# A change to a kernel

A Trainium2 kernel in Tile for eight cores. Each change is traced through the code before it is run; then its result is given, and at the end why.

## The inputs

From the reference program:

~~~python
D_MODEL = 1024
BATCH = 1
SEQ = 256
DEPTH = 2
HEAD_DIM = 64
HEADS_PER_GROUP = 4
ATTN_GROUPS = ((128, 1), (512, 4), (2048, 16))
N_GROUPS = len(ATTN_GROUPS)
ATTN_HEADS = HEADS_PER_GROUP * N_GROUPS
QKV_W = ATTN_HEADS * HEAD_DIM
ATTN_OUT_W = HEADS_PER_GROUP * HEAD_DIM
CONV_W = D_MODEL
CONV_K = 31
D_FF = 2816
ROPE_THETA = 10000.0
EPS = 1e-6
N_BRANCH = 2
N_IN = 3 * QKV_W + 2 * CONV_W + N_BRANCH * D_MODEL
SPLITS = (QKV_W, 2 * QKV_W, 3 * QKV_W, 3 * QKV_W + 2 * CONV_W)
N_MOD = 9
NEG_INF = -1e30
kernel_name = "hybrid_dilated_attn_conformer_conv_macaron"
_drawn_inputs = setup_float32
def setup_float32(seed: int = 0) -> dict:
    key = jax.random.key(0)
    ks = jax.random.split(key, 20)
    f32 = jnp.float32
    nrm = lambda k, shape, scale: (jax.random.normal(k, shape, f32) * scale)
    return {
        "x": nrm(ks[0], (BATCH, SEQ, D_MODEL), 1.0),
        "c": nrm(ks[1], (BATCH, D_MODEL), 1.0),
        "ada_w": nrm(ks[2], (DEPTH, D_MODEL, N_MOD * D_MODEL), 0.5 * D_MODEL ** -0.5),
        "ada_b": nrm(ks[3], (DEPTH, N_MOD * D_MODEL), 0.02),
        "norm_g": 1.0 + nrm(ks[4], (DEPTH, 3, D_MODEL), 0.02),
        "ffn_wg": nrm(ks[5], (DEPTH, 2, D_MODEL, D_FF), D_MODEL ** -0.5),
        "ffn_wu": nrm(ks[6], (DEPTH, 2, D_MODEL, D_FF), D_MODEL ** -0.5),
        "ffn_wd": nrm(ks[7], (DEPTH, 2, D_FF, D_MODEL), D_FF ** -0.5),
        "w_in": nrm(ks[8], (DEPTH, D_MODEL, N_IN), D_MODEL ** -0.5),
        "attn_wo": nrm(ks[9], (DEPTH, ATTN_OUT_W, D_MODEL), ATTN_OUT_W ** -0.5),
        "conv_w": nrm(ks[10], (DEPTH, CONV_K, CONV_W), CONV_K ** -0.5),
        "conv_b": nrm(ks[11], (DEPTH, CONV_W), 0.02),
        "conv_ln_g": 1.0 + nrm(ks[12], (DEPTH, CONV_W), 0.02),
        "conv_ln_b": nrm(ks[13], (DEPTH, CONV_W), 0.02),
        "conv_wo": nrm(ks[14], (DEPTH, CONV_W, D_MODEL), CONV_W ** -0.5),
        "w_out": nrm(ks[15], (DEPTH, D_MODEL, D_MODEL), D_MODEL ** -0.5),
        "final_g": 1.0 + nrm(ks[16], (D_MODEL,), 0.02),
    }
def setup_float32(seed=0):
    import zlib
    import numpy as np
    out = dict(_drawn_inputs(seed))
    spreads = {}
    factors = {'ada_b': 2.75,
     'norm_g': 7.876,
     'conv_b': 29.986,
     'conv_ln_g': 57.306,
     'conv_ln_b': 51.159,
     'final_g': 8.21}
    for name, (base, spread) in spreads.items():
        noise = np.random.default_rng([zlib.crc32(name.encode()), seed]).standard_normal(out[name].shape)
        drawn = base * np.exp(spread * noise) if base else spread * noise
        out[name] = __import__('jax').numpy.asarray(drawn.astype(out[name].dtype))
    for name, factor in factors.items():
        out[name] = (out[name] * factor).astype(out[name].dtype)
    return out
def setup_inputs():
    return {k: jnp.asarray(v).astype(jnp.bfloat16) for k, v in setup_float32(0).items()}
~~~

## The kernel

This version passes the check below.

~~~python
from contextlib import ExitStack
import heapq
import numpy as np
import ml_dtypes
import concourse.bass as bass
from concourse import mybir
BF = mybir.dt.bfloat16
F32 = mybir.dt.float32
HF = mybir.dt.float16
I32 = mybir.dt.int32
ALU = mybir.AluOpType
ACTF = mybir.ActivationFunctionType
AX = mybir.AxisListType
RG = [list(range(8))]
DEPTH = 2
D = 1024
EPS = 1e-6
NCH = 2
PART_OF_GATE = (1, 3, 3)
PART_OF_NORM = (0, 2, 3)
ENGINES = ("pe", "dve", "act", "dma")
LAG = 6.0
FILL = 0.9
AHEAD = 1.0
LONG = 0.5
TC = 128
TL = 16
KT = 8
FW = [128, 128, 96]
MAGIC = 1595932672.0
RS0, RS1, RS2 = 3.1702726378772197, -2.6554011322111015, 0.663144764791419
class Order:
    def __init__(self, slots):
        self.heap, self.n, self.now, self.rank = [], 0, 0.0, {}
        self.free, self.at, self.parked, self.ready = {}, {}, {}, {}
        self.slots, self.taken, self.done, self.queue = slots, {}, {}, {}
    def push(self, t, chain, cmd):
        self.n += 1
        heapq.heappush(self.heap, (t, self.n, chain, cmd))
    def spawn(self, gen, wait=0.0, rank=1):
        self.push(self.now + wait, [gen, rank, 0.0], ("then",))
    def set(self, event):
        self.at[event] = self.now
        for chain in self.parked.pop(event, ()):
            self.push(self.now, chain, ("then",))
    def hold(self, eng, time):
        self.free[eng] = max(self.now, self.free.get(eng, 0.0)) + time
    def slot_free(self, tag):
        k = self.taken.get(tag, 0) - self.slots[tag]
        return k < 0 or k in self.done.setdefault(tag, set())
    def take(self, tag):
        k = self.taken.get(tag, 0)
        self.taken[tag] = k + 1
        return k
    def give(self, tag, k):
        self.done.setdefault(tag, set()).add(k)
        while self.queue.get(tag) and self.slot_free(tag):
            self.push(self.now, self.queue[tag].pop(0), ("got", self.take(tag)))
    def go_on(self, chain, value, end):
        try:
            cmd = chain[0].send(value)
        except StopIteration:
            return
        if cmd[0] in ENGINES:
            self.n += 1
            self.ready.setdefault(cmd[0], []).append((end, self.n, chain, cmd))
        else:
            self.push(end, chain, cmd)
    def next_start(self):
        best = None
        for eng, waiting in self.ready.items():
            if waiting:
                t = max(self.free.get(eng, 0.0), min(w[0] for w in waiting))
                if best is None or t < best[0]:
                    best = (t, eng)
        return best
    def run(self):
        while True:
            best = self.next_start()
            if self.heap and (best is None or self.heap[0][0] <= best[0]):
                self.now, _, chain, cmd = heapq.heappop(self.heap)
                if cmd[0] == "on" and cmd[1] not in self.at:
                    self.parked.setdefault(cmd[1], []).append(chain)
                elif cmd[0] == "slot":
                    if not self.queue.get(cmd[1]) and self.slot_free(cmd[1]):
                        self.go_on(chain, self.take(cmd[1]), self.now)
                    else:
                        self.queue.setdefault(cmd[1], []).append(chain)
                elif cmd[0] is None:
                    self.go_on(chain, None, self.now + cmd[1] + cmd[2])
                else:
                    self.go_on(chain, cmd[1] if cmd[0] == "got" else None, self.now)
            elif best is not None:
                self.now, eng = best
                def rank(w):
                    return self.rank.get(w[2][1], w[2][1]) + (w[3][3] if len(w[3]) > 3 else 0.0)
                w = min((w for w in self.ready[eng] if w[0] <= self.now), key=lambda w: (rank(w), w[0], w[1]))
                for u in self.ready[eng]:
                    if rank(u) < rank(w) and AHEAD * (u[0] - self.now) < self.now + w[3][1] - u[0]:
                        w = u
                self.now = max(self.now, w[0])
                self.ready[eng].remove(w)
                gap = self.now - self.free.get(eng, 0.0)
                if eng == "pe":
                    self.idle(gap)
                end = self.now + w[3][1]
                self.free[eng] = end
                self.go_on(w[2], gap, end + w[3][2])
            else:
                break
        assert not self.parked and not any(self.queue.values())
def input_shard_spec():
    A = ("core_a", "core_b", "hbm")
    return {
        "c": (None, A),
        "ada_w": (None, A, None),
        "ffn_wg": (None, None, None, A),
        "ffn_wu": (None, None, None, A),
        "ffn_wd": (None, None, A, None),
        "attn_wo": (None, None, A),
        "conv_w": (None, None, A),
        "conv_b": (None, A),
        "conv_ln_g": (None, A),
        "conv_ln_b": (None, A),
        "conv_wo": (None, None, A),
        "w_out": (None, A, None),
    }
def _consts():
    ident = np.eye(128, dtype=np.float32)
    pm = np.zeros((128, 128), np.float32)
    for h in range(2):
        for i in range(32):
            pm[h * 64 + 32 + i, h * 64 + i] = -1.0
            pm[h * 64 + i, h * 64 + 32 + i] = 1.0
    eps = np.zeros((128, 128), np.float32)
    hi = np.float32(ml_dtypes.bfloat16(D * EPS))
    eps[0], eps[1] = hi, D * EPS - hi
    cb = np.concatenate([ident, pm, eps], axis=1).astype(ml_dtypes.bfloat16)
    half = 32
    inv = 10000.0 ** (-(np.arange(half, dtype=np.float64) * 2.0 / 64))
    ang = np.arange(256)[None, :] * inv[:, None]
    cos = np.tile(np.cos(ang), (4, 1))
    sin = np.tile(np.sin(ang), (4, 1))
    rope = np.concatenate([cos, sin], axis=1).astype(np.float32)
    masks = np.zeros((3, 128, 384), np.float32)
    t = np.arange(256)
    for g, (w, d) in enumerate(((128, 1), (512, 4), (2048, 16))):
        dt = t[:, None] - t[None, :]
        ok = (dt >= 0) & (dt % d == 0) & (dt // d <= w // d)
        m = np.where(ok, 0.0, -1e30)
        masks[g, :, 0:128] = m[0:128, 0:128]
        masks[g, :, 128:384] = m[128:256, :]
    return cb, rope, masks.astype(ml_dtypes.bfloat16)
def kernel(tc, ins, outs):
    nc = tc.nc
    pid = nc.partition_id()
    cb_np, rope_np, mask_np = _consts()
    cb_d = nc.inline_tensor(cb_np, name="k_cb")
    rope_d = nc.inline_tensor(rope_np, name="k_rope")
    mask_d = nc.inline_tensor(mask_np, name="k_mask")
    out = outs[0]
    cnt = [0]
    with ExitStack() as ctx, tc.sbuf_pool(name="wts", bufs=1) as wp, tc.sbuf_pool(name="work", bufs=2) as sp, \
            tc.psum_pool(name="ps", bufs=1) as ps:
        def nm(p):
            cnt[0] += 1
            return f"{p}_{cnt[0]}"
        def W(tag, shape, dt=BF, bufs=1):
            return wp.tile(shape, dt, name=nm(tag), tag=tag, bufs=bufs)
        def S(tag, shape, dt=HF, bufs=1):
            return sp.tile(shape, dt, name=nm(tag), tag=tag, bufs=bufs)
        PB = {"A": 4, "D": 2, "M": 2}
        def P(tag, shape, dt=F32):
            return ps.tile(shape, dt, name=nm("ps" + tag), tag="ps" + tag, bufs=PB[tag])
        hist = []
        nout = [3]
        def small(o, i):
            nc.scalar.dma_start(out=o, in_=i)
        def load2(o, i, axis=1):
            n = o.shape[axis] // 2
            if nout[0] == 3:
                load(o, i)
            else:
                for h in (0, 1):
                    part = (slice(None),) * axis + (slice(h * n, (h + 1) * n),)
                    load(o[part], i[part])
        def load(o, i, paced=True):
            b = nc.sync.dma_start(out=o, in_=i)
            if paced:
                if len(hist) >= nout[0]:
                    tc.add_manual_dep(
                        b.ins, hist[-nout[0]].ins.name,
                        mybir.DependencyInfo(mybir.DependencyClass.Sync, mybir.DependencyReason.DATA),
                        reason="pace loads")
                hist.append(b)
            return b
        def free(o, i):
            load(o, i, paced=False)
        c_sb = S("c_sb", [128, 1], BF)
        small(c_sb[:], ins["c"].rearrange("o p -> p o"))
        cb = W("cb", [128, 384])
        small(cb[:], cb_d[:, :])
        ident = cb[:, 0:128]
        pm = cb[:, 128:256]
        epsr = cb[0:2, 256:384]
        xr = S("xr", [32, D], BF)
        t0 = S("t0", [128, 1], F32)
        nc.vector.memset(t0[:], 0.0)
        nc.scalar.activation(t0[:], t0[:], ACTF.Tanh)
        PARTS = ((0, 16), (16, 24), (24, 40), (40, 72))
        ada_t = {}
        def load_ada(l, part, n0, n1):
            lo, hi = PARTS[part][0] * 128, PARTS[part][1] * 128
            if (l, part) not in ada_t:
                ada_t[l, part] = W(f"ada{part}", [128, hi - lo])
            t = ada_t[l, part]
            for a in range(n0 * 128, n1 * 128, 1024):
                load2(t[:, a - lo:a - lo + 1024], ins["ada_w"][l, :, a:a + 1024])
        ffn_t = {}
        def load_gu(l, i):
            wg = W("wg", [128, KT, 352], bufs=3)
            wu = W("wu", [128, KT, 352], bufs=3)
            ffn_t[l, i] = [wg, wu, None]
            for t, n in ((wg, "ffn_wg"), (wu, "ffn_wu")):
                v = ins[n][l, i].rearrange("(k p) f -> p k f", p=128)
                for k0, k1 in ((0, 3), (3, 6), (6, 8)) if nout[0] == 3 else ((0, 2), (2, 4), (4, 6), (6, 8)):
                    load(t[:, k0:k1, :], v[:, k0:k1, :])
        def load_wd(l, i):
            wd = W("wd", [128, 3, D], bufs=3)
            ffn_t[l, i][2] = wd
            for k in range(2):
                load2(wd[:, k, :], ins["ffn_wd"][l, i, k * 128:(k + 1) * 128, :])
            load2(wd[0:96, 2, :], ins["ffn_wd"][l, i, 256:352, :])
        vec_t = {}
        def load_vec(l, q):
            va = S("vecA", [96, 128], BF, bufs=2)
            q(va[0:72, :], ins["ada_b"][l].rearrange("(t p) -> t p", p=128))
            q(va[72:96, :], ins["norm_g"][l].rearrange("i (t p) -> (i t) p", p=128))
            vec_t[l] = [va, None, None]
        def load_vec2(l):
            vb = S("vecB", [41, 128], BF, bufs=2)
            free(vb[0:31, :], ins["conv_w"][l])
            free(vb[31:32, :], ins["conv_ln_g"][l:l + 1, :])
            free(vb[32:33, :], ins["conv_ln_b"][l:l + 1, :])
            free(vb[33:41, :], ins["final_g"][:].rearrange("(t p) -> t p", p=128))
            br = S("vecC", [1, 128], BF, bufs=2)
            free(br[:], ins["conv_b"][l:l + 1, :])
            vec_t[l][1:] = [vb, br]
        mix_t = {}
        hsel = pid % 6
        def load_mix(l):
            w = ins["w_in"][l]
            d = {}
            for n, off in (("q", hsel * 128), ("k", 768 + hsel * 128),
                           ("g", 3328 + pid * 128), ("a", 2304 + pid * 128), ("v", 1536 + hsel * 128),
                           ("ga", 4352 + pid * 128), ("gc", 5376 + pid * 128)):
                t = W("wi_" + n, [128, KT, 128], bufs=2)
                for h in range(2):
                    load2(t[:, 4 * h:4 * h + 4], w[h * 512:(h + 1) * 512, bass.ds(off, 128)].rearrange("(k p) f -> p k f", p=128))
                d[n] = t
            t = W("cwo", [128, 8, 128], bufs=2)
            for h in range(2):
                load2(t[:, 4 * h:4 * h + 4], ins["conv_wo"][l, h * 512:(h + 1) * 512, :].rearrange("(r p) f -> p r f", p=128))
            d["cwo"] = t
            t = W("awo", [128, 2, 128], bufs=2)
            load(t[:], ins["attn_wo"][l].rearrange("(r p) f -> p r f", p=128))
            d["awo"] = t
            t = W("wout", [128, D], bufs=2)
            load2(t[:], ins["w_out"][l])
            d["wout"] = t
            mix_t[l] = d
        ones_bf = W("ones_bf", [128, 128])
        nc.vector.memset(ones_bf[:], 1.0)
        ident_h = W("ident_h", [128, 128], HF)
        nc.vector.tensor_copy(ident_h[:], ident)
        wrm = W("wrm", [128, 512], HF)
        nc.vector.memset(wrm[:], 0.5)
        qzs = []
        for c in range(NCH):
            t = W(f"qz{c}", [128, 2, TC], HF)
            nc.vector.memset(t[:], 0.0)
            qzs.append(t)
        recv = {}
        for c in range(NCH):
            recv["h", c] = S(f"hT{c}", [128, 8, KT, TL])
            recv["r", c] = S(f"rcv{c}", [128, 8, KT, TL])
            recv["s", c] = S(f"sT{c}", [128, 8, TC])
            recv["x", c] = recv["s", c]
            recv["o", c] = S(f"oT{c}", [128, 8, TC])
            recv["st", c] = S(f"ste{c}", [128, 8, 2], F32)
            recv["ml", c] = S(f"mle{c}", [128, 8, 4], F32)
            recv["f", c] = S(f"fo{c}", [128, KT, 128], BF)
        for p, (n0, n1) in enumerate(PARTS):
            recv["ada", p] = S(f"ade{p}", [128, 8, n1 - n0], F32)
        NSEM = 2 * len(PARTS) + DEPTH * NCH * 10 + NCH
        cc = ctx.enter_context(tc.collective(
            replica_groups=RG, shared_outs=[t[:] for k, t in recv.items() if k[0] != "x"], sems=NSEM))
        used = [0]
        def exchange(key, i, **pat):
            o = recv[key][:]
            if key[0] == "x":
                o = o.rearrange("p r (k t) -> p r k t", t=TL)
            sem = cc.sems[used[0]]
            used[0] += 1
            inc = cc.remote_dma_broadcast_einops(o, i, remote_sem=sem, **pat)
            cc.wait_inc(sem, inc, acquire=[o])
            return recv[key]
        for c in range(NCH):
            free(xr[c * TL:(c + 1) * TL, :], ins["x"][0, bass.ds(pid * TL + c * TC, TL), :])
        load_ada(0, 0, 0, 16)
        load_vec(0, small)
        load_gu(0, 0)
        load_ada(0, 1, 16, 24)
        load_wd(0, 0)
        load_vec2(0)
        load_ada(0, 2, 24, 40)
        rope = W("rope", [128, 512], F32)
        load(rope[:], rope_d[:, :])
        masks = W("masks", [128, 384])
        load(masks[:], mask_d[bass.ds(hsel // 2, 1)].rearrange("o p f -> (o p) f"))
        load_mix(0)
        nout[0] = 4
        load_ada(0, 3, 40, 72)
        load_gu(0, 1)
        load_wd(0, 1)
        load_vec(1, free)
        load_vec2(1)
        load_ada(1, 0, 0, 16)
        load_ada(1, 1, 16, 24)
        load_ada(1, 2, 24, 40)
        load_ada(1, 3, 40, 72)
        load_gu(1, 0)
        load_wd(1, 0)
        load_mix(1)
        load_gu(1, 1)
        load_wd(1, 1)
        par = nc.vector.partition_id() % 2
        ET = mybir.EngineType
        ctx.enter_context(tc.manual_schedule(engines={ET.PE, ET.DVE, ET.Activation, ET.Pool}))
        ct = S("ct", [128, 1], F32)
        nc.scalar.activation(ct[:], c_sb[:], ACTF.Tanh, scale=0.5)
        c2 = S("c2", [128, 1], F32)
        nc.vector.tensor_scalar(c2[:], c_sb[:], 0.5, None, ALU.mult)
        sc = W("sc", [128, 1], HF)
        nc.vector.scalar_tensor_tensor(sc[:], ct[:], 1.0, c2[:], ALU.add, ALU.mult)
        V, A_, T = nc.vector, nc.scalar, nc.tensor
        HOP = 0.13
        MM = 0.067
        SEND = ("dma", 0.95, 0.65)
        TINY = ("dma", 0.3, 0.45)
        FIRST = 2.5
        GEN = 0.5
        od = Order(PB)
        xs, mod, vA, vB, diag, st = {}, {}, {}, {}, {}, {}
        def bc_t(v):
            return v.unsqueeze(2).to_broadcast([128, KT, TL])
        def warm(gap):
            n = min(int((gap - 0.35) * FILL / 0.27), 12)
            if n > 0 and od.now > 5.0 and od.slot_free("A") and not od.queue.get("A"):
                k = od.take("A")
                t = P("A", [128, 512])
                for _ in range(n):
                    T.matmul(t[:], lhsT=ident_h[:], rhs=wrm[:], start=True, stop=True)
                od.give("A", k)
        od.idle = warm
        for c in range(NCH):
            od.rank["c", c] = 1
        def rsqrt(v, n, tag):
            yield ("dve", 0.08, HOP)
            y0 = S(tag + "y0", [128, n], I32)
            V.tensor_scalar(y0[:], v.bitcast(I32), -0.5, MAGIC, ALU.mult, ALU.add)
            y = y0[:].bitcast(F32)
            yield ("dve", 0.08, HOP)
            t = S(tag + "t", [128, n], F32)
            V.tensor_tensor(t[:], y, v, ALU.mult)
            yield ("dve", 0.08, HOP)
            a = S(tag + "a", [128, n], F32)
            V.tensor_tensor(a[:], t[:], y, ALU.mult)
            yield ("dve", 0.08, HOP)
            b = S(tag + "b", [128, n], F32)
            V.scalar_tensor_tensor(b[:], a[:], RS1, a[:], ALU.add, ALU.mult)
            yield ("dve", 0.08, HOP)
            z = S(tag + "z", [128, n], F32)
            V.scalar_tensor_tensor(z[:], b[:], RS0, y, ALU.add, ALU.mult)
            return z[:]
        def ada(l, part, early=None):
            n0, n1 = PARTS[part]
            n = n1 - n0
            k = yield ("slot", "A")
            yield ("pe", 0.026 * n, HOP)
            pt = P("A", [128, n])
            w = ada_t[l, part]
            for t in range(n):
                T.matmul(pt[:, t:t + 1], lhsT=w[:, t * 128:(t + 1) * 128], rhs=sc[:], start=True, stop=True)
            yield ("dve", 0.1, HOP)
            loc = S(f"adl{part}", [128, n], F32)
            V.tensor_copy(loc[:], pt[:])
            od.give("A", k)
            yield (None, 0.0, GEN)
            yield TINY
            exchange(("ada", part), loc[:], repeat="R p f -> S p R f")
            yield ("on", ("vA", l))
            yield ("dve", 0.3, HOP)
            red = S(f"adr{part}", [128, n], F32)
            V.tensor_reduce(red[:], recv["ada", part][:].rearrange("p r t -> p t r"), AX.X, ALU.add)
            yield ("dve", 0.1, HOP)
            m = S(f"mod{part}", [128, n], F32, bufs=2)
            V.tensor_tensor(m[:], red[:], vA[l][:, n0:n1], ALU.add)
            yield ("dve", 0.08 * (n // 8), HOP)
            for j in range(n0 // 8, n1 // 8):
                src = m[:, j * 8 - n0:j * 8 - n0 + 8]
                i, kind = j // 3, j % 3
                if kind == 0:
                    mod[l, i, "B"] = src
                elif kind == 1:
                    a = S(f"A{i}", [128, KT], F32, bufs=2)
                    V.scalar_tensor_tensor(a[:], src, 1.0, vA[l][:, 72 + i * 8:80 + i * 8], ALU.add, ALU.mult)
                    mod[l, i, "A"] = a[:]
                else:
                    a = S(f"G{i}", [128, KT], F32, bufs=2)
                    V.tensor_scalar(a[:], src, 0.5 if i == 1 else 8.0, None, ALU.mult)
                    mod[l, i, "G"] = a[:]
            yield ("then",)
            od.set(("mod", l, part))
        def vecs(l):
            k = yield ("slot", "M")
            yield ("pe", 0.1, HOP)
            pa = P("M", [128, 96], BF)
            T.transpose(pa[:], vec_t[l][0][:], ident[0:96, 0:96])
            yield ("dve", 0.2, 0.0)
            a = W("vA", [128, 96], F32, bufs=2)
            V.tensor_copy(a[:, 0:72], pa[:, 0:72])
            V.tensor_scalar(a[:, 72:96], pa[:, 72:96], 32.0 * RS2, None, ALU.mult)
            vA[l] = a
            od.give("M", k)
            od.set(("vA", l))
        def vecs2(l):
            k = yield ("slot", "M")
            yield ("pe", 0.1, HOP)
            pb = P("M", [128, 41], BF)
            T.transpose(pb[:], vec_t[l][1][:], ident[0:41, 0:41])
            yield ("dve", 0.1, HOP)
            hb = W("vH", [128, 41], F32, bufs=2)
            V.tensor_scalar(hb[:], pb[:], 0.5, None, ALU.mult)
            V.tensor_scalar(hb[:, 31:32], pb[:, 31:32], 0.5 * RS2, None, ALU.mult)
            od.give("M", k)
            vB[l] = hb
            diag[l] = W("diag", [128, 31, 128], bufs=2)
            for j in range(31):
                yield ("dve", 0.09, 0.12)
                V.tensor_scalar(diag[l][:, j, :], ident, vB[l][:, j:j + 1], None, ALU.mult)
                yield ("then",)
            od.set(("diag", l))
        def rstd(c):
            yield ("act", 0.2, HOP)
            sq = S(f"sq{c}", [128, KT, TL], BF)
            A_.activation(sq[:], xs[c][:], ACTF.Square)
            k = yield ("slot", "M")
            yield ("pe", 0.2, HOP)
            ms = P("M", [128, TL])
            T.matmul(ms[:], lhsT=epsr, rhs=ones_bf[0:2, 0:TL], start=True, stop=False)
            for j in range(KT):
                T.matmul(ms[:], lhsT=ones_bf[:], rhs=sq[:, j, :], start=False, stop=j == KT - 1)
            r = yield from rsqrt(ms[:], TL, f"n{c}")
            od.give("M", k)
            return r
        def norm(l, i, c):
            late = (l, i) == (0, 1)
            xa = S(f"xa{c}", [128, KT, TL], F32)
            h1 = S(f"h1{c}", [128, KT, TL], F32)
            if not late:
                yield ("on", ("mod", l, PART_OF_NORM[i]))
                V.tensor_tensor(xa[:], xs[c][:], bc_t(mod[l, i, "A"]), ALU.mult)
                od.hold("dve", 0.2)
            r = (yield from rstd(c)).unsqueeze(1).to_broadcast([128, KT, TL])
            if late:
                yield ("dve", 0.2, HOP)
                V.tensor_tensor(xa[:], xs[c][:], r, ALU.mult)
                yield ("on", ("mod", l, PART_OF_NORM[i]))
            yield ("dve", 0.2, HOP)
            V.tensor_tensor(h1[:], xa[:], bc_t(mod[l, i, "A"]) if late else r, ALU.mult)
            yield ("dve", 0.2, HOP)
            h = S(f"hl{c}", [128, KT, TL])
            V.tensor_tensor(h[:], h1[:], bc_t(mod[l, i, "B"]), ALU.add)
            yield (None, 0.0, GEN)
            yield SEND
            exchange(("h", c), h[:], repeat="R p k t -> S p R k t")
        def first(c):
            r = yield from rstd(c)
            yield ("dve", 0.2, HOP)
            h1 = S(f"hl{c}", [128, KT, TL])
            V.tensor_tensor(h1[:], xs[c][:], r.unsqueeze(1).to_broadcast([128, KT, TL]), ALU.mult)
            yield (None, 0.0, GEN)
            yield ("dma", 0.95, FIRST)
            raw = exchange(("x", c), h1[:], repeat="R p k t -> S p R k t")[:].rearrange("p r (k t) -> p r k t", t=TL)
            yield ("on", ("mod", 0, 0))
            h = S(f"snd{c}", [128, 8, KT, TL])
            for k in range(0, KT, 2):
                yield ("dve", 0.2, HOP)
                V.tensor_scalar(h[:, :, k, :], raw[:, :, k, :], mod[0, 0, "A"][:, k:k + 1], mod[0, 0, "B"][:, k:k + 1],
                                ALU.mult, ALU.add)
                A_.activation(h[:, :, k + 1, :], raw[:, :, k + 1, :], ACTF.Identity, scale=mod[0, 0, "A"][:, k + 1:k + 2],
                              bias=mod[0, 0, "B"][:, k + 1:k + 2])
                od.hold("act", 0.25)
            yield ("then",)
            st["h0", c] = h
            od.set("first")
        def final(c):
            yield ("on", ("diag", DEPTH - 1))
            fg = S(f"fg{c}", [128, KT], F32)
            V.tensor_scalar(fg[:], vB[DEPTH - 1][:, 33:41], 64.0 * RS2, None, ALU.mult)
            xa = S(f"xa{c}", [128, KT, TL], F32)
            V.tensor_tensor(xa[:], xs[c][:], bc_t(fg[:]), ALU.mult)
            od.hold("dve", 0.3)
            r = yield from rstd(c)
            yield ("dve", 0.2, HOP)
            h = S(f"hf{c}", [128, KT, TL])
            V.tensor_tensor(h[:], xa[:], r.unsqueeze(1).to_broadcast([128, KT, TL]), ALU.mult)
            k = yield ("slot", "M")
            yield ("pe", 0.1, HOP)
            fp = P("M", [128, 128], HF)
            T.transpose(fp[:], h[:].rearrange("p k t -> p (k t)"), ident_h[:])
            yield ("act", 0.16, HOP)
            fl = S(f"fl{c}", [128, 128], BF)
            A_.copy(fl[:], fp[:])
            od.give("M", k)
            yield ("then",)
            yield ("on", ("ffn", DEPTH - 1, 2, NCH - 1))
            fo = exchange(("f", c), fl[:], repeat="R (k t) d -> S (R t) k d", sizes=dict(k=KT, t=TL))
            nc.sync.dma_start(out=out[0, c * TC:(c + 1) * TC, :], in_=fo[:].rearrange("p k d -> p (k d)"))
        def send_partial(Dp, ks, c):
            yield ("dve", 0.6, HOP)
            snd = S(f"snd{c}", [128, 8, KT, TL])
            v = snd[:].rearrange("p s d t -> p d s t")
            for h, eng in enumerate((V.tensor_copy, A_.copy)):
                eng(v[:, 4 * h:4 * h + 4], Dp[h][:].rearrange("p d (s t) -> p d s t", t=TL))
                od.give("D", ks[h])
            od.hold("act", 0.48)
            yield (None, 0.0, GEN)
            yield SEND
            exchange(("r", c), snd[:], rearrange="R p S k t -> S p R k t")
        def update(l, i, c):
            rcv = recv["r", c]
            yield ("on", ("mod", l, PART_OF_GATE[i]))
            k = yield ("slot", "M")
            yield ("pe", 8 * MM, HOP)
            sm = P("M", [128, KT, TL])
            for r in range(8):
                T.matmul(sm[:], lhsT=ident_h[:], rhs=rcv[:, r], start=r == 0, stop=r == 7)
            yield ("dve", 0.2, HOP)
            t = S(f"rt{c}", [128, KT, TL], F32)
            V.tensor_tensor(t[:], sm[:], bc_t(mod[l, i, "G"]), ALU.mult)
            od.give("M", k)
            yield ("dve", 0.2, HOP)
            xn = S(f"x{c}", [128, KT, TL], F32, bufs=2)
            V.tensor_tensor(xn[:], t[:], xs[c][:], ALU.add)
            xs[c] = xn
        def scale_up(u, z, fw):
            yield ("act", 0.2, HOP)
            A_.activation(u[0:fw], z[0:fw, 1, :], ACTF.Copy, scale=1.0 / 32)
        def swish(z, u, k, f, fw, a, c, event):
            yield ("dve", 0.26, -0.26)
            m = S(f"sg{c}", [128, TC], F32, bufs=2)
            V.tensor_tensor(m[0:fw], z[0:fw, 0, :], u[0:fw], ALU.mult)
            yield ("act", 0.2, HOP)
            th = S(f"th{c}", [128, TC], F32, bufs=2)
            A_.activation(th[0:fw], z[0:fw, 0, :], ACTF.Tanh, scale=0.5)
            yield ("dve", 0.2, HOP)
            V.scalar_tensor_tensor(a[0:fw, f, :], th[0:fw], 1.0, m[0:fw], ALU.add, ALU.mult)
            od.give("A", k)
            yield ("then",)
            od.set(event)
        def ffn(l, i, c):
            wg, wu, wd = ffn_t[l, i]
            hT = st.pop(("h0", c), recv["h", c])
            a = S(f"act{c}", [128, 3, TC])
            for f, fw in enumerate(FW):
                k = yield ("slot", "A")
                z = None
                u = S(f"us{c}", [128, TC], F32, bufs=2)
                for j, w in ((1, wu), (0, wg)):
                    yield ("pe", 8 * MM, 0.0, LONG)
                    if j == 0:
                        od.spawn(scale_up(u, z, fw), HOP, ("c", c))
                    else:
                        z = P("A", [128, 2, TC])
                    for kk in range(KT):
                        T.matmul(z[0:fw, j, :], lhsT=w[:, kk, f * 128:f * 128 + fw], rhs=hT[:, :, kk, :],
                                 start=kk == 0, stop=kk == KT - 1)
                yield ("then",)
                od.spawn(swish(z, u, k, f, fw, a, c, ("act", l, i, c, f)), HOP, ("c", c))
            ks = []
            for _ in range(2):
                ks.append((yield ("slot", "D")))
            Dp = [P("D", [128, 4, TC]) for _ in range(2)]
            for f, fw in enumerate(FW):
                yield ("on", ("act", l, i, c, f))
                yield ("pe", 8 * MM, 0.0)
                for d in range(KT):
                    T.matmul(Dp[d // 4][:, d % 4, :], lhsT=wd[0:fw, f, d * 128:(d + 1) * 128], rhs=a[0:fw, f, :],
                             start=f == 0 and d % 4 == 0, stop=f == 2 and d % 4 == 3)
            yield (None, 0.0, HOP)
            yield from send_partial(Dp, ks, c)
        def proj(o, w, hT):
            for k in range(KT):
                T.matmul(o, lhsT=w[:, k, :], rhs=hT[:, :, k, :], start=k == 0, stop=k == KT - 1)
        def conv(l, c):
            w, cbuf, hT = mix_t[l], st[l]["cbuf"], recv["h", c]
            k = yield ("slot", "A")
            yield ("pe", 8 * MM, 0.0, LONG)
            zc = P("A", [128, 2, TC])
            proj(zc[:, 1, :], w["g"], hT)
            yield ("pe", 8 * MM, HOP, LONG)
            proj(zc[:, 0, :], w["a"], hT)
            yield ("act", 0.16, HOP)
            th = S(f"cth{c}", [128, TC], F32)
            A_.activation(th[:], zc[:, 1, :], ACTF.Tanh, scale=0.5)
            yield ("dve", 0.2, HOP)
            V.scalar_tensor_tensor(cbuf[:, 30 + c * TC:30 + (c + 1) * TC], th[:], 1.0, zc[:, 0, :], ALU.add, ALU.mult)
            od.give("A", k)
            yield ("then",)
            od.set(("cbuf", l, c))
            yield ("on", ("cbuf", l, 0))
            yield ("on", ("diag", l))
            k = yield ("slot", "A")
            cp = P("A", [128, TC])
            T.matmul(cp[:], lhsT=ones_bf[0:1, :], rhs=vec_t[l][2][:], start=True, stop=False)
            for k0, k1 in ((0, 6), (6, 12), (12, 18), (18, 24), (24, 31)):
                yield ("pe", (k1 - k0) * MM, 0.0 if k1 < 31 else HOP, LONG)
                for j in range(k0, k1):
                    T.matmul(cp[:], lhsT=cbuf[:, c * TC + j:c * TC + j + TC], rhs=diag[l][:, j, :],
                             start=False, stop=j == 30)
            yield ("act", 0.5, HOP)
            sl = S(f"stl{c}", [128, 2], F32)
            yb = S(f"yb{c}", [128, TC])
            A_.activation(yb[:], cp[:], ACTF.Identity, accum_out=sl[:, 0:1])
            yq = S(f"yq{c}", [128, TC], F32)
            A_.activation(yq[:], cp[:], ACTF.Square, accum_out=sl[:, 1:2])
            od.give("A", k)
            yield (None, 0.0, GEN)
            yield TINY
            exchange(("st", c), sl[:], repeat="R p f -> S p R f")
            yield ("dve", 0.09, HOP)
            sm = S(f"lns{c}", [128, 2], F32)
            V.tensor_reduce(sm[:], recv["st", c][:].rearrange("p r t -> p t r"), AX.X, ALU.add)
            yield ("dve", 0.21, HOP)
            nq = S(f"lnq{c}", [128, 1], F32)
            V.scalar_tensor_tensor(nq[:], sm[:, 0:1], -1.0 / (D * D), sm[:, 0:1], ALU.mult, ALU.mult)
            se = S(f"lns_{c}", [128, 1], F32)
            V.tensor_scalar(se[:], sm[:, 1:2], 1.0 / D, EPS, ALU.mult, ALU.add)
            mu = S(f"lnn{c}", [128, 1], F32)
            V.tensor_scalar(mu[:], sm[:, 0:1], 1.0 / D, None, ALU.mult)
            yield ("dve", 0.07, HOP)
            ve = S(f"lnw{c}", [128, 1], F32)
            V.tensor_scalar(ve[:], nq[:], se[:], EPS, ALU.add, ALU.max)
            z = yield from rsqrt(ve[:], 1, f"l{c}")
            yield ("dve", 0.22, HOP)
            x2 = S(f"lny{c}", [128, TC])
            V.tensor_scalar(x2[:], yb[:], mu[:], z, ALU.subtract, ALU.mult)
            k = yield ("slot", "M")
            yield ("pe", 0.1, HOP)
            xt = P("M", [128, TC], HF)
            T.transpose(xt[:], x2[:], ident_h[:])
            yield ("dve", 0.32, HOP)
            zh = S(f"lnz{c}", [128, TC], F32)
            V.tensor_scalar(zh[:], xt[:], vB[l][:, 31:32], vB[l][:, 32:33], ALU.mult, ALU.add)
            od.give("M", k)
            yield ("act", 0.2, HOP)
            th = S(f"lnt{c}", [128, TC], F32)
            A_.activation(th[:], zh[:], ACTF.Tanh)
            yield ("dve", 0.2, HOP)
            s = S(f"lno{c}", [128, TC])
            V.scalar_tensor_tensor(s[:], th[:], 1.0, zh[:], ALU.add, ALU.mult)
            yield (None, 0.0, GEN)
            yield SEND
            exchange(("s", c), s[:], repeat="R p f -> S p R f")
            yield ("then",)
            od.set(("s", l, c))
        def gates(l, c):
            w, hT = mix_t[l], recv["h", c]
            k = yield ("slot", "A")
            yield ("pe", 8 * MM, 0.0)
            z = P("A", [128, 2, TC])
            proj(z[:, 0, :], w["ga"], hT)
            yield ("pe", 8 * MM, HOP)
            proj(z[:, 1, :], w["gc"], hT)
            yield ("act", 0.26, HOP)
            tg = S(f"tg{c}", [128, 2, TC], F32)
            A_.activation(tg[:], z[:], ACTF.Tanh, scale=0.5)
            od.give("A", k)
            yield ("then",)
            st["tg", c] = tg
            od.set(("tg", l, c))
        def coef(l, c, ml):
            yield TINY
            exchange(("ml", c), ml[:], repeat="R p f -> S p R f")
            yield ("dve", 0.08, HOP)
            sel = recv["ml", c][:, 0:6, :].rearrange("p (g e) v -> p g e v", e=2)[:, :, bass.ds(par, 1), :].rearrange(
                "p g e v -> p g (e v)")
            M = S(f"aM{c}", [128, 2], F32)
            V.tensor_reduce(M[:], sel[:, :, 0:2].rearrange("p g v -> p v g"), AX.X, ALU.max)
            yield ("dve", 0.15, HOP)
            dm = S(f"adm{c}", [128, 4, 2], F32)
            V.tensor_tensor(dm[:, 0:3, :], sel[:, :, 0:2], M[:].unsqueeze(1).to_broadcast([128, 3, 2]), ALU.subtract)
            V.tensor_tensor(dm[:, 3, :], ml[:, 0:2], M[:], ALU.subtract)
            yield ("act", 0.1, HOP)
            ew = S(f"aew{c}", [128, 4, 2], F32)
            A_.activation(ew[:], dm[:], ACTF.Exp, scale=0.125)
            yield ("dve", 0.08, HOP)
            lw = S(f"alw{c}", [128, 3, 2], F32)
            V.tensor_tensor(lw[:], ew[:, 0:3, :], sel[:, :, 2:4], ALU.mult)
            yield ("dve", 0.08, HOP)
            Z = S(f"aZ{c}", [128, 2], F32)
            V.tensor_reduce(Z[:], lw[:].rearrange("p g v -> p v g"), AX.X, ALU.add)
            yield ("dve", 0.08, HOP)
            rz = S(f"arz{c}", [128, 2], F32)
            V.reciprocal(rz[:], Z[:])
            yield ("dve", 0.08, HOP)
            cf = S(f"acf{c}", [128, 2], F32)
            V.tensor_tensor(cf[:], rz[:], ew[:, 3, :], ALU.mult)
            yield ("then",)
            st["cf", c] = cf
            od.set(("cf", l, c))
        def mix(l, c):
            w, hT = mix_t[l], recv["h", c]
            if l not in st:
                cbuf = S("cbuf", [128, 30 + 256])
                V.memset(cbuf[:, 0:30], 0.0)
                st[l] = dict(cbuf=cbuf, kT=S("kT", [128, 256]), v=S("v", [128, 2, 128]))
            cbuf = st[l]["cbuf"]
            kT, v, qz, nk = st[l]["kT"], st[l]["v"], qzs[c], c + 1
            k = yield ("slot", "A")
            yield ("pe", 8 * MM, 0.0, LONG)
            z = P("A", [128, 2, TC])
            proj(z[:, 0, :], w["q"], hT)
            yield ("pe", 8 * MM, 0.0, LONG)
            proj(z[:, 1, :], w["k"], hT)
            yield ("then",)
            yield (None, 0.0, HOP)
            od.spawn(conv(l, c), 0.0, ("c", c))
            yield ("dve", 0.67, 0.0)
            qk = S(f"qk{c}", [128, 2, 2, TC])
            tb = rope[:].rearrange("p (s t) -> p s t", s=2)
            for s_ in range(2):
                V.tensor_tensor(
                    qk[:, s_], z[:, 0:2, :],
                    tb[:, s_, c * TC:(c + 1) * TC].unsqueeze(1).to_broadcast([128, 2, TC]), ALU.mult)
            od.give("A", k)
            k = yield ("slot", "A")
            yield ("pe", 8 * MM, 0.0, LONG)
            zv = P("A", [128, TC])
            proj(zv[:], w["v"], hT)
            km = yield ("slot", "M")
            yield ("pe", 4 * MM, 0.0)
            rp = P("M", [128, 2, TC])
            T.matmul(rp[:], lhsT=ident, rhs=qk[:, 0], start=True, stop=False)
            T.matmul(rp[:], lhsT=pm, rhs=qk[:, 1], start=False, stop=True)
            yield ("act", 0.16, 0.0)
            vT = S(f"vT{c}", [128, TC])
            A_.copy(vT[:], zv[:])
            od.give("A", k)
            yield ("act", 0.48, HOP)
            for h in range(2):
                A_.copy(qz[h * 64:(h + 1) * 64, h, :], rp[h * 64:(h + 1) * 64, 0, :])
            A_.copy(kT[:, c * TC:(c + 1) * TC], rp[:, 1, :])
            od.give("M", km)
            yield ("then",)
            od.set(("k", l, c))
            yield ("on", ("k", l, 0))
            ks = yield ("slot", "A")
            yield ("pe", 4 * nk * MM, HOP)
            sc_ = P("A", [128, 2, nk * TC])
            mk = masks[:, 0:128] if c == 0 else masks[:, 128:384]
            for h in range(2):
                T.matmul(sc_[:, h, :], lhsT=ident, rhs=mk, start=True, stop=False)
                T.matmul(sc_[:, h, :], lhsT=qz[:, h, :], rhs=kT[:, 0:nk * TC], start=False, stop=True)
            yield ("then",)
            od.spawn(gates(l, c), 0.0, 3)
            ml = S(f"ml{c}", [128, 4], F32)
            if nk == 1:
                yield ("dve", 0.33, HOP)
                V.tensor_reduce(ml[:, 0:2], sc_[:], AX.X, ALU.max)
            else:
                for h in range(2):
                    yield ("dve", 0.33, HOP * h)
                    V.tensor_reduce(ml[:, h:h + 1], sc_[:, h, :], AX.X, ALU.max)
            yield ("dve", 0.07, HOP)
            nb = S(f"nb{c}", [128, 2], F32)
            V.tensor_scalar(nb[:], ml[:, 0:2], -0.125, None, ALU.mult)
            pr = S(f"pr{c}", [128, 2, nk * TC])
            for h in range(2):
                yield ("act", 0.25 + 0.1 * nk, HOP * h)
                A_.activation(pr[:, h, :], sc_[:, h, :], ACTF.Exp, scale=0.125, bias=nb[:, h:h + 1],
                              accum_out=ml[:, 2 + h:3 + h])
            od.give("A", ks)
            yield ("then",)
            od.spawn(coef(l, c, ml), GEN, ("c", c))
            k = yield ("slot", "M")
            yield ("pe", MM, 0.0)
            vp = P("M", [128, TC], HF)
            T.transpose(vp[:], vT[:], ident_h[:])
            pT = S(f"pT{c}", [128, 2, nk, TC])
            ka, tps = [], []
            for h in range(2):
                ka.append((yield ("slot", "A")))
                yield ("pe", nk * MM, 0.0)
                tp = P("A", [128, nk, TC], HF)
                for j in range(nk):
                    T.transpose(tp[:, j, :], pr[:, h, j * TC:(j + 1) * TC], ident_h[:])
                tps.append(tp)
            yield (None, 0.0, HOP)
            yield ("act", 0.2, 0.0)
            A_.copy(pT[:, 1], tps[1][:])
            yield ("dve", 0.33, HOP)
            V.tensor_copy(v[:, c, :], vp[:])
            V.tensor_copy(pT[:, 0], tps[0][:])
            od.give("M", k)
            od.give("A", ka[0])
            od.give("A", ka[1])
            k = yield ("slot", "M")
            yield ("pe", 2 * nk * 0.035, HOP)
            op = P("M", [128, 2, 64])
            for h in range(2):
                for j in range(nk):
                    T.matmul(op[:, h, :], lhsT=pT[:, h, j, :], rhs=v[:, j, h * 64:(h + 1) * 64],
                             start=j == 0, stop=j == nk - 1)
            yield ("act", 0.16, HOP)
            ou = S(f"ou{c}", [128, 2, 64], F32)
            A_.copy(ou[:], op[:])
            od.give("M", k)
            yield ("on", ("cf", l, c))
            yield ("dve", 0.2, HOP)
            o = S(f"ao{c}", [128, 2, 64])
            V.tensor_tensor(o[:], ou[:], st["cf", c][:].unsqueeze(2).to_broadcast([128, 2, 64]), ALU.mult)
            k = yield ("slot", "M")
            yield ("pe", 0.1, HOP)
            op = P("M", [128, TC], HF)
            T.transpose(op[:], o[:].rearrange("p h e -> p (h e)"), ident_h[:])
            yield ("act", 0.16, HOP)
            oo = S(f"aoT{c}", [128, TC])
            A_.copy(oo[:], op[:])
            od.give("M", k)
            yield (None, 0.0, GEN)
            yield SEND
            exchange(("o", c), oo[:], repeat="R p f -> S p R f")
            od.set(("o", l, c))
            yield ("on", ("s", l, c))
            yield ("on", ("tg", l, c))
            k = yield ("slot", "A")
            yield ("pe", 14 * MM, HOP)
            yp = P("A", [128, 2, TC])
            oT, sT, tg = recv["o", c], recv["s", c], st["tg", c]
            for r in range(6):
                T.matmul(yp[:, 0, :], lhsT=w["awo"][:, r % 2, :], rhs=oT[:, r, :], start=r == 0, stop=r == 5)
            for r in range(8):
                T.matmul(yp[:, 1, :], lhsT=w["cwo"][:, r, :], rhs=sT[:, r, :], start=r == 0, stop=r == 7)
            yield ("dve", 0.4, HOP)
            y2 = S(f"y2{c}", [128, 2, TC], F32)
            for j in range(2):
                V.scalar_tensor_tensor(y2[:, j, :], tg[:, j, :], 1.0, yp[:, j, :], ALU.add, ALU.mult)
            od.give("A", k)
            yield ("dve", 0.2, HOP)
            y = S(f"y{c}", [128, TC])
            V.tensor_tensor(y[:], y2[:, 0, :], y2[:, 1, :], ALU.add)
            ks = []
            for _ in range(2):
                ks.append((yield ("slot", "D")))
            yield ("pe", KT * MM, HOP)
            Dp = [P("D", [128, 4, TC]) for _ in range(2)]
            for d in range(KT):
                T.matmul(Dp[d // 4][:, d % 4, :], lhsT=w["wout"][:, d * 128:(d + 1) * 128], rhs=y[:], start=True, stop=True)
            yield ("then",)
            od.set(("mixed", l, c))
            yield from send_partial(Dp, ks, c)
        def chunk(c):
            yield from first(c) if c == 0 else norm(0, 0, c)
            for l in range(DEPTH):
                for i in range(3):
                    if i == 1:
                        yield from mix(l, c)
                    else:
                        yield from ffn(l, i // 2, c)
                        od.set(("ffn", l, i, c))
                    yield from update(l, i, c)
                    if i < 2:
                        yield from norm(l, i + 1, c)
                    elif l + 1 < DEPTH:
                        yield from norm(l + 1, 0, c)
                    else:
                        yield from final(c)
        def begin():
            k = yield ("slot", "M")
            yield ("pe", 0.3, HOP)
            xp = P("M", [128, KT, 32], BF)
            for j in range(KT):
                T.transpose(xp[:, j, :], xr[:, j * 128:(j + 1) * 128], ident[0:32, 0:32])
            yield ("dve", 0.4, HOP)
            for c in range(NCH):
                xs[c] = S(f"x{c}", [128, KT, TL], F32, bufs=2)
                V.tensor_copy(xs[c][:], xp[:, :, c * TL:(c + 1) * TL])
            od.give("M", k)
            yield ("then",)
            for c in range(NCH):
                od.spawn(chunk(c), LAG * c, ("c", c))
            od.spawn(vecs(0), 0.6, 3)
            od.spawn(ada(0, 0), 1.5)
        def after(event, gen, wait=0.0):
            yield ("on", event)
            yield (None, 0.0, wait)
            yield from gen
        od.spawn(begin(), 0.0, 0)
        od.spawn(after(("act", 0, 0, 0, 2), ada(0, 1)), 0.0, 0)
        od.spawn(after(("ffn", 0, 0, 0), vecs2(0)), 0.0, 3)
        od.spawn(after(("act", 0, 0, 1, 0), ada(0, 2)), 0.0, 0)
        od.spawn(after(("o", 0, 0), ada(0, 3)), 0.0, 0)
        for l in range(1, DEPTH):
            od.spawn(after(("mixed", l - 1, 0), vecs(l)), 0.0, 3)
            od.spawn(after(("mixed", l - 1, 0), vecs2(l)), 0.0, 4)
            od.spawn(after(("mixed", l - 1, NCH - 1), ada(l, 0)), 0.0, 3)
            od.spawn(after(("ffn", l - 1, 2, 0), ada(l, 1)), 0.0, 3)
            od.spawn(after(("ffn", l - 1, 2, NCH - 1), ada(l, 2)), 0.0, 3)
            od.spawn(after(("ffn", l - 1, 2, NCH - 1), ada(l, 3)), 0.0, 3)
        od.run()
~~~

## The check

Each version is built for the chip and then run in the instruction-level simulator with its race detector on. The run must end, and the outputs must be finite and agree with the reference within bounds. A version can fail by a data race, a semaphore race, a deadlock, NaN or inf, wrong values, a read of memory that it has not written, or a refusal by the build. The simulator fills memory that was never written with NaN and refuses most reads of bytes that still belong to an earlier tile. Tile gives a tile its slot at its first write; tiles of one tag take their slots in the order in which the code first writes them, while other ready work may be reordered; a deadlock over slots is found when the kernel is built.

## Change 1, to the kernel above

~~~diff
--- before.py
+++ after.py
@@ -273,6 +273,8 @@
         nc.vector.memset(ones_bf[:], 1.0)
         ident_h = W("ident_h", [128, 128], HF)
         nc.vector.tensor_copy(ident_h[:], ident)
+        ident_f = W("ident_f", [128, 128], F32)
+        nc.vector.tensor_copy(ident_f[:], ident)
         wrm = W("wrm", [128, 512], HF)
         nc.vector.memset(wrm[:], 0.5)
         qzs = []
@@ -512,18 +514,26 @@
             xa = S(f"xa{c}", [128, KT, TL], F32)
             V.tensor_tensor(xa[:], xs[c][:], bc_t(fg[:]), ALU.mult)
             od.hold("dve", 0.3)
-            r = yield from rstd(c)
-            yield ("dve", 0.2, HOP)
-            h = S(f"hf{c}", [128, KT, TL])
-            V.tensor_tensor(h[:], xa[:], r.unsqueeze(1).to_broadcast([128, KT, TL]), ALU.mult)
-            k = yield ("slot", "M")
-            yield ("pe", 0.1, HOP)
-            fp = P("M", [128, 128], HF)
-            T.transpose(fp[:], h[:].rearrange("p k t -> p (k t)"), ident_h[:])
-            yield ("act", 0.16, HOP)
+            yield ("act", 0.2, HOP)
+            sq = S(f"sq{c}", [128, KT, TL], BF)
+            A_.activation(sq[:], xs[c][:], ACTF.Square)
+            km = yield ("slot", "M")
+            yield ("pe", 0.3, HOP)
+            ms = P("M", [128, 1])
+            T.matmul(ms[:], lhsT=epsr, rhs=ones_bf[0:2, 0:1], start=True, stop=False)
+            for j in range(KT):
+                T.matmul(ms[:], lhsT=sq[:, j, :].unsqueeze(1).to_broadcast([128, KT, TL]), rhs=ones_bf[:, 0:1],
+                         start=False, stop=j == KT - 1)
+            k = yield ("slot", "A")
+            yield ("pe", 0.3, HOP)
+            fp = P("A", [128, 128])
+            T.transpose(fp[:], xa[:].rearrange("p k t -> p (k t)"), ident_f[:])
+            r = yield from rsqrt(ms[:], 1, f"f{c}")
+            od.give("M", km)
+            yield ("dve", 0.2, HOP)
             fl = S(f"fl{c}", [128, 128], BF)
-            A_.copy(fl[:], fp[:])
-            od.give("M", k)
+            V.tensor_scalar(fl[:], fp[:], r, None, ALU.mult)
+            od.give("A", k)
             yield ("then",)
             yield ("on", ("ffn", DEPTH - 1, 2, NCH - 1))
             fo = exchange(("f", c), fl[:], repeat="R (k t) d -> S (R t) k d", sizes=dict(k=KT, t=TL))
~~~

### Trace

1. The diff, hunk by hunk.
   - Hunk 1 adds `ident_f`, a [128, 128] F32 tile in the `wts` pool under a new tag, written by a Vector copy of `ident`.
   - Hunk 2, in `final(c)`, drops `rstd(c)`, the tile `hf{c}`, the fp16 transpose in an "M" bank and the Scalar copy.
   - It adds its own Square into `sq{c}`, and `ms` [128, 1] in an "M" bank through matmuls whose stationary operand is a broadcast of `sq`.
   - It adds an fp32 transpose of `xa` into an "A" bank, `rsqrt` on one column with tags `f{c}y0/t/a/b/z`, and a Vector `tensor_scalar` into `fl{c}`.

2. `ident_f`: who writes it before the first read? `nc.vector.tensor_copy(ident_f[:], ident)` converts the bf16 0s and 1s exactly, and it stands before `manual_schedule` opens. `ident` comes from `cb`, filled by `small(cb[:], cb_d[:, :])`. The first read is in `final`, and Tile orders it behind the copy. All 128x128 elements are written.

3. Is the new sum of squares the right number on each partition? The output row is m = k*16 + t, the column order of `sq[:, j, :].unsqueeze(1).to_broadcast([128, KT, TL])`. For j = 0, row m gets the sum over partitions p of sq[p, 0, t]; row 0 and row 16 both get token 0. A middle trip, j = 4, adds sq[p, 4, t]; j = 7 ends the group with the eighth 128 features. Row 127 (k = 7, t = 15) thus holds token 15's total over 1024 features. The eps matmul has K = 2: `epsr` is [2, 128] and `ones_bf[0:2, 0:1]` is [2, 1], so every row gets hi + lo = D*EPS. This equals the old `ms[:, t]`, laid out by row instead of by column.

4. Accumulation bits. The first matmul into `ms` has `start=True`, covers 128 partitions and column 0, and clears its bank. The eight later ones have `start=False` and name the same rows and column, so each adds. By the Trainium skill's PSUM page a second group opened in the same bank could spoil this; `ms` has its own bank, and the transpose goes to an "A" tile. Nothing else opens a group there.

5. Operand legality of those matmuls. `sq` and `ones_bf` are both bf16; the stationary count is 8*16 = 128 columns, the output is [128, 1] fp32, N = 1. The zero step is a free-dimension step, and partitions come from dim 0, stepping one row. The SBUF page describes an operand as a start address plus step/count pairs in a 4-D layout, which holds [0, 8], [1, 16]. The tensor engine page gives a column-step range for fast weight load that includes 0. N = 1 streams also occur in `ada`. A builder rule against a three-dimensional stationary pattern would be a refusal; no printed line states one.

6. The fp32 transpose. `xa` is F32 [128, 8, 16], flattened to 128 columns, contiguous since the tile is dense. `ident_f` is F32 and `fp` defaults to F32, so input, identity and output dtypes agree. The PSUM page says transposes write the input dtype uncast and mentions an fp32 one. Output is 512 bytes in one 2 KiB bank. Row k*16 + t, column p holds xa[p, k, t].

7. Is the scaling applied along the right axis? `V.tensor_scalar(fl[:], fp[:], r, None, ALU.mult)` takes r = `z[:]`, a [128, 1] F32 SBUF scalar. Row k*16 + t is multiplied by the rstd of token t, from step 3. Old result: (xa*r) transposed; new result: transpose, then times r. They are equal up to rounding, and the fp16 step is gone. The constant 64*RS2 in `fg` and the RS scaling in `rsqrt` are untouched. One PSUM tensor input, one SBUF pointer scalar, bf16 output in SBUF: allowed for Vector.

8. `rsqrt(ms[:], 1, ...)`: its first instruction reads the PSUM column as I32, its second reads `y` from SBUF and `v` from PSUM, a single PSUM tensor input. Later ones read SBUF only. The new tags `f0y0` through `f1z` clash with no `fg`, `fl` or `fo` tag. Every tile is written before it is read.

9. Slot accounting: is any bank given back early? `od.give("M", km)` follows the whole of `rsqrt`, after both reads of `ms` were emitted. `od.give("A", k)` follows the `tensor_scalar` that reads `fp`. Each `P(...)` comes after its own `slot` grant. `take` m needs entry m minus slots done, so at most 2 "M" and 4 "A" tiles are open at once.

10. Hold-and-wait: `final` now holds "M" while asking for "A". Elsewhere `mix` holds "A" (`zv`) while asking for "M". Can a cycle close? It would need a chain that holds "M" and waits for "A", and a chain that holds "A" and waits for "M". Only two chunk chains exist, each in one place; `conv` gives its "A" before asking for "M", and `gates`, `swish` and `ada` return "A" without an "M". With `final(0)` on one "M" and chunk 1 still in `ffn(1, 1, 1)`, the swish chains free "A" freely. With both chunks in `final`, each wants one "A" of four. `warm` takes and gives "A" at once. No cycle closes.

11. Reused single-buffer tags. `sq{c}` is rewritten after the earlier `rstd` matmuls read it, and `xa{c}` after its earlier readers; Tile tracks these, and the code emits those readers first. The new PE read of `xa` follows its Vector write by a tracked dependency. Removing `rstd` drops no explicit wait: the `("diag", 1)` wait before `fg` and the `("ffn", 1, 2, 1)` wait before the exchange both remain.

12. Exchange: `fl` keeps shape [128, 128] BF and the (k t) row order, so `repeat="R (k t) d -> S (R t) k d"` reads as before. The number of `cc.sems` used is unchanged, and on every core the order comes from the same host-side run. The writer moves from Scalar to Vector, a tracked producer.

13. Space: `ident_f` adds 512 bytes per partition, the two `hf` tiles free 512, and ten tiny tiles add about 320 at 32 each. Growth is small.

14. Weighing. No ordering, slot, shape or value fault survives. The riskiest new access is the stationary broadcast `sq[:, j, :].unsqueeze(1).to_broadcast(...)`, closed by its 128 columns matching the 128 rows of `ms` and by a legal free-dimension pattern; next is "M" held across the "A" request, closed by step 10. The forecast is a pass, with a build refusal of that operand as the remaining doubt.

Verdict before the run: it passes the check (chance of passing: 88 in 100).

### Result

The version was refused by the build.

~~~text
AssertionError: matmul: the stationary operand (lhsT) lowers to [[128, 128], [0, 8], [1, 16]], which must be a [K, M] pattern with exactly one free dimension (got 3 dims including the partition dim); slice or rearrange lhsT so its free dims merge (the compiler back end: "RHS AP can only have one free dimension")
~~~

## Trying a fix

The build refuses a stationary operand that lowers to [[128, 128], [0, 8], [1, 16]]: 128 partitions, then two free dimensions, where exactly one is allowed. It comes from change 1's `lhsT=sq[:, j, :].unsqueeze(1).to_broadcast([128, KT, TL])` in `final`. `KT` = 8 gives the zero-step dimension and `TL` = 16 the unit-step one. Eight repeats of sixteen columns cannot merge into one step, so no slice or rearrange of `sq` helps. Step 5 of the trace named this kind of refusal only as a doubt. This repair supplies 128 real columns, in order k*16 + t, for each j. The squares are therefore written already repeated into a dense tile, whose last two dimensions merge. Repeating at the write keeps the eight matmuls, their rounding and the per-row `ms`; exchanging the operands would put the sums back along columns. The other stationary operands in `final`, `epsr` and the flattened `xa`, have one free dimension.

~~~diff
--- before.py
+++ after.py
@@ -515,7 +515,9 @@
             V.tensor_tensor(xa[:], xs[c][:], bc_t(fg[:]), ALU.mult)
             od.hold("dve", 0.3)
-            yield ("act", 0.2, HOP)
-            sq = S(f"sq{c}", [128, KT, TL], BF)
-            A_.activation(sq[:], xs[c][:], ACTF.Square)
+            sqr = S(f"sqr{c}", [128, KT, KT, TL], BF)
+            for j in range(KT):
+                yield ("dve", 0.2, HOP)
+                xj = xs[c][:, j, :].unsqueeze(1).to_broadcast([128, KT, TL])
+                V.tensor_tensor(sqr[:, j], xj, xj, ALU.mult)
             km = yield ("slot", "M")
             yield ("pe", 0.3, HOP)
@@ -523,5 +525,5 @@
             T.matmul(ms[:], lhsT=epsr, rhs=ones_bf[0:2, 0:1], start=True, stop=False)
             for j in range(KT):
-                T.matmul(ms[:], lhsT=sq[:, j, :].unsqueeze(1).to_broadcast([128, KT, TL]), rhs=ones_bf[:, 0:1],
+                T.matmul(ms[:], lhsT=sqr[:, j].rearrange("p m t -> p (m t)"), rhs=ones_bf[:, 0:1],
                          start=False, stop=j == KT - 1)
             k = yield ("slot", "A")
~~~

Each `sqr[:, j]` is a dense block of 8*16 elements, so the stationary operand lowers to one free dimension of 128 and the refusal goes. Broadcast inputs of this shape already feed `tensor_tensor` elsewhere. All 1024 elements are written before the matmuls. The new tiles cost 2048 bytes per partition for each of two chunks, and the printed tiles appear to leave that room. The fp32 transpose and the `ms` column remain untested behind the first refusal, which is the main doubt. Chance of passing: 85 in 100.

The patched version passed the check.

The run confirms that the dense `sqr[:, j]` is accepted as a stationary operand, and that the fp32 transpose, the one-column `ms` and the space pass with it; the patched version was not run on a chip. The patch cures the fault for the check. It gives up the Scalar Square, replaced by eight Vector multiplies, and 2048 bytes per partition for each chunk. No other printed `lhsT` needs mending.

## Why change 1 failed

The rule that decides the case comes from the message: a matmul's stationary operand is a [K, M] pattern with one free dimension. Two free dimensions with counts above 1 merge only where the outer step equals the inner step times the inner count. A zero-step repeat in front of a run with a non-zero step never meets that. Before the change `rstd` used `ones_bf[:]` as `lhsT` and gave `sq` as `rhs`, so the squares were never stationary.

On a chip. The build refuses this version, so no program exists and nothing reaches a chip.

The trace in hindsight. Step 5 went wrong. It reached the right operand, and even named the rule that would refuse it, but then leaned on a 4-D layout "which holds [0, 8], [1, 16]" and on "no printed line states one". That the general operand layout has room for more dimensions was taken to mean that the stationary operand may use them.

The printed code offered a hint, not the rule: passing `lhsT` operands such as `w[:, k, :]`, `pT[:, h, j, :]` and `ones_bf[:]` each reduce to one contiguous free run, while a multi-dimensional pattern such as `hT[:, :, k, :]` appears only as `rhs`. For fast weight load the Trainium skill's TensorE page gives a column count and a single column step, so the range that step 5 cites says nothing for a pattern with two free dimensions.

Step 14 listed this operand as riskiest yet called it closed. Step 10's list of chains is incomplete: `mix` also holds "M" (`vp`) while it asks for "A" (`tp`). The patched version keeps the request order of the change in `final`, "M" before "A", and passed, so its conclusion of no deadlock held in that run.

To carry over. When a change builds a matmul's `lhsT` from a broadcast or strided view, write out its [step, count] pairs and check that the free dimensions merge into one; a zero-step repeat in front of a contiguous run does not merge.
